# A change to a kernel

A Trainium2 kernel in raw Bass. Each change is traced through the code before it is run; then its result is given, and at the end why.

## The inputs

From the reference program:

~~~python
D_MODEL = 1024
BATCH = 1
SEQ = 256
DEPTH = 2
GRID_W = 64
CTX_LEN = 256
HEAD_DIM = 64
FOURIER_GROUPS = 4
FOURIER_GROUP_CH = 64
FOURIER_W = FOURIER_GROUPS * FOURIER_GROUP_CH
G_HEADS = 8
G_KV = 2
G_GROUP = G_HEADS // G_KV
W_HEADS = 4
W_KV = 2
W_GROUP = W_HEADS // W_KV
WINDOW = 128
Q_BLOCK = 128
N_BRANCH = 3
SPLIT_SIZES = (FOURIER_W,
               G_HEADS * HEAD_DIM, G_KV * HEAD_DIM, G_KV * HEAD_DIM,
               W_HEADS * HEAD_DIM, W_KV * HEAD_DIM, W_KV * HEAD_DIM,
               N_BRANCH * D_MODEL)
IN_W = sum(SPLIT_SIZES)
ROPE_THETA = 10000.0
N_EXPERTS = 16
CAPACITY_FACTOR = 2
EXPERT_FF = D_MODEL
EPS = 1e-6
NEG_INF = -1e30
MEM_LEN = 256
RMS_EPS = 1e-6
ROPE_THETA_2 = 500000.0
ROPE_FRACTION = 4
MOBA_HEADS = 6
MOBA_DIM = 64
MOBA_BLOCK = 256
MOBA_TOPK = 3
MOBA_Q_BLOCK = 64
DIFF_HEADS = 4
DIFF_QK_DIM = 32
DIFF_V_DIM = 64
SB_HEADS = 6
SB_DIM = 64
XATTN_HEADS = 4
XATTN_DIM = 128
MOBA_W = MOBA_HEADS * MOBA_DIM
SB_W = SB_HEADS * SB_DIM
def setup_inputs(seed=0):
    out = dict(first_inputs(seed))
    for name, value in second_inputs(seed + 1).items():
        if name != "x":
            out[name + "_2"] = value
    return out
def setup_inputs(seed=0):
    import zlib
    import numpy as np
    out = dict(_drawn_inputs(seed))
    spreads = {}
    factors = {'b_ada': 3.779,
     'norm1_g': 4.07,
     'q_norm_g': 8.0,
     'k_norm_g': 8.0,
     'sink': 8.0,
     'norm2_g': 2.988,
     'attn_norm_g_2': 3.559,
     'diff_lambda_q1_2': 4.236,
     'diff_lambda_k1_2': 4.689,
     'diff_head_norm_g_2': 8.0,
     'xattn_norm_g_2': 8.0,
     'mem_norm_g_2': 8.0,
     'final_norm_g_2': 2.734}
    for name, (base, spread) in spreads.items():
        noise = np.random.default_rng([zlib.crc32(name.encode()), seed]).standard_normal(out[name].shape)
        drawn = base * np.exp(spread * noise) if base else spread * noise
        out[name] = __import__('jax').numpy.asarray(drawn.astype(out[name].dtype))
    for name, factor in factors.items():
        out[name] = (out[name] * factor).astype(out[name].dtype)
    return out
~~~

## The kernel

This version passes the check below. Parts that the changes do not touch are left out, as marked.

~~~python
from contextlib import ExitStack
import concourse.bass as bass
from concourse import mybir
F32 = mybir.dt.float32
I32 = mybir.dt.int32
BF16 = mybir.dt.bfloat16
ALU = mybir.AluOpType
ACT = mybir.ActivationFunctionType
X_AXIS = mybir.AxisListType.X
P = 128
D = 1024
KC = D // P
SEQ = 256
# ... lines 14 to 19 left out
COL = 512
# ... lines 21 to 66 left out
def shared_signals():
# ... lines 68 to 81 left out
    for group, stages in (("att", attention), ("norm", norms), ("bank", linear)):
        total = {}
        for tag, *counts in stages:
            counts = counts[0] if len(counts) == 1 else {w: counts[0] for w in counts[1].split()}
            for what, n in counts.items():
                shared[f"{tag}_{what}"] = (f"{group}_{what}", total.get(what, 0))
# ... lines 88 to 106 left out
for bank in range(2):
    LAYER0[f"lin_mm{bank}"] = LAYER0[f"lin_rd{bank}"] = sum(b == bank for b, _ in BANK_OF.values())
# ... lines 109 to 120 left out
def build(nc, a, out, ctx):
    def sb(name, n):
        return ctx.enter_context(nc.sbuf_tensor(name, [P, n], F32))
# ... lines 124 to 140 left out
    bars = ctx.enter_context(nc.sbuf_tensor("bars", [P, 4 * P], BF16))
    unit = ctx.enter_context(nc.sbuf_tensor("unit", [P, P], BF16))
    before = sb("before", 2 * SEQ)
# ... lines 144 to 167 left out
    psum = ctx.enter_context(nc.psum_tensor("ps", [P, 8 * COL], F32))
    ps = [psum[:, i * COL:(i + 1) * COL] for i in range(8)]
# ... lines 170 to 209 left out
    BAND = [bars[:, t * P:(t + 1) * P] for t in range(2)]
    CAUSAL, STRICT = bars[:, 2 * P:3 * P], bars[:, 3 * P:4 * P]
# ... lines 212 to 313 left out
        bank, n = BANK_OF[name]
# ... lines 315 to 328 left out
    def out_ready(l, n, t, what):
        b, turn = out_turn(l, n, t)
        return at(f"out@{l}_{what}{b}", turn)
# ... lines 332 to 337 left out
    def act_root(act, tag, turn, c, width, told="sq"):
        y = st[:, RS + c.start:RS + c.stop]
        act.wait_ge(*at(f"{tag}_{told}", turn))
# ... lines 341 to 374 left out
    def pairs_pe(pe, tag, pairs):
        N = len(pairs)
        def scores(i):
# ... lines 378 to 383 left out
            if u["mask"] is not None:
                pe.wait_ge(sem("bars"), 1)
                for h in range(2):
                    mm = pe.matmul(ps[2 * (i % 2) + h][:, u["barred"]:u["barred"] + P], unit[:, :], u["mask"],
# ... lines 388 to 471 left out
    def _(sp):
# ... lines 473 to 476 left out
                sp.dma_start(slot(i)[:, c0:c0 + k * n].rearrange("p (k n) -> p k n", k=k), src
                             ).then_inc(sem(f"slab_landed{i % RING}"), 16)
        for t in range(2):
            sp.wait_ge(*at("result", t + 1))
            sp.dma_start(out[0, t * P:(t + 1) * P, :], X[:, t, :]).then_inc(sem("stored"), 16)
        sp.wait_ge(*at("stored", 32))
    @block.gpsimd
    def _(gp):
        def load(dst, src, name):
            gp.dma_start(dst, src).then_inc(sem(name), 16)
        for t in range(2):
            load(X[:, t, :], a["x"][0, t * P:(t + 1) * P, :], "ld_x")
            load(X[:, 2 + t, :], a["ctx"][0, t * P:(t + 1) * P, :], "ld_x")
        gp.wait_ge(*at("ada_mm@0", 3))
        for name, dst in (("k_before", before), ("k_rope1", rope1)):
            load(dst[:, :], a[name], "ld_const")
        load(mask[:, :], a["k_band"][:, P:3 * P], "ld_const")
        load(iota[:, :], a["k_iota"].broadcast_to([P, 32]), "ld_const")
        load(inv2[:, :], a["k_inv2"].broadcast_to([P, 8]), "ld_const")
        for l in range(DEPTH):
            for n, g in enumerate(("q_norm_g", "k_norm_g")):
                load(gains[:, (2 * l + n) * HD:(2 * l + n + 1) * HD],
                     a[g][l:l + 1, :].broadcast_to([P, HD]), "ld_const")
            load(hgain[:, l * HD:(l + 1) * HD], a["diff_head_norm_g_2"][l:l + 1, :].broadcast_to([P, HD]), "ld_const")
            load(sinks[:, l * WH:(l + 1) * WH], a["sink"][l:l + 1, :].broadcast_to([P, WH]), "ld_const")
            for n, v in enumerate(("q1", "k1", "q2", "k2")):
                load(lamb[:, (4 * l + n) * 32:(4 * l + n + 1) * 32],
                     a[f"diff_lambda_{v}_2"][l:l + 1, :].broadcast_to([P, 32]), "ld_const")
            load(WR[:, l].rearrange("p (q i) e -> p q i e", i=2), a["w_router"][l].rearrange("(q p i) e -> p q i e", p=P, i=2), "ld_const")
        for t in range(2):
            load(posi[:, t:t + 1], a["positions_2"][0, t * P:(t + 1) * P].rearrange("(p o) -> p o", o=1), "ld_const")
        for l in range(DEPTH):
            if l:
                gp.wait_ge(*at("selw@0", 8))
            load(DFT, a["k_dft"].rearrange("(t p) n -> p t n", p=P), f"ld_dft@{l}")
            load(DC, a["k_dftc"].rearrange("a p n -> p a n"), f"ld_dft@{l}")
        gp.wait_ge(*at("x_mid@1", 1))
        for t in range(2):
            load(MEM[:, t, :], a["mem_2"][0, t * P:(t + 1) * P, :], "ld_mem")
        load(FG, a["final_g"].rearrange("(o d) -> o d", o=1).broadcast_to([P, D]), "ld_b2")
        load(mask[:, 0:P], a["k_causal"][:, 0:P], "ld_b2")
        gp.wait_ge(*read("O00", 1))
        load(FG2, a["final_norm_g_2"].rearrange("(o d) -> o d", o=1).broadcast_to([P, D]), "ld_fg")
    @block.tensor
    def _(pe):
        def turn_vectors():
            pe.wait_ge(*at("ld_vec1", 16 * VEC1_LOADS))
            pe.transpose(ps[1][:, 0:64], vec1[0:64, :], ident[0:64, 0:64]).then_inc(sem("vec_turned"), 1)
            pe.wait_ge(*at("ld_vec0", 16 * VEC0_LOADS))
            for i in range(2):
                pe.transpose(ps[0][:, P + 24 * i:P + 24 * (i + 1)], PAIRED[:, i:2 * P:2], ident[0:24, 0:24])
            pe.transpose(ps[0][:, 0:P], vec0[:, :], ident[:, :]).then_inc(sem("vec_turned"), 1)
        def ada_product(n, b=6, held=False):
            l, s = divmod(n, 12)
            m = ada_place(l, s)
            i = where[("ada", l, s)]
            w = slab_view(i)
            slab_wait(pe, i)
            if n == 0:
                pe.wait_ge(*at("ct", 1))
            elif n >= ADA_LAST:
                pe.wait_ge(*at(f"ada_done@{l}", s))
            else:
                pe.wait_ge(*(at(f"ada_row@{l}", m) if m else at("ada_row@0", 12)))
            for k in range(KC):
                for j in range(4):
                    mm = pe.matmul(ps[b][32 * j:32 * j + 32, 0:P], CT[:, k, :],
                                   w[:, k, paired(j) if 6 <= s < 10 else slice(j * P, j * P + P)],
                                   start=(k == 0), stop=(k == KC - 1))
            mm.then_inc(sem(f"ada_mm@{l}"), 1)
            if not held:
                last_release(pe)
        def ada_turn(n, b=7):
            l, s = divmod(n, 12)
            m = ada_place(l, s)
            pe.wait_ge(*at(f"ada_row@{l}", m + 1))
            if n:
                pe.wait_ge(*(at(f"ada_done@{l}", m) if m else at("ada_done@0", 12)))
            pe.transpose(ps[b][:, 0:P], diag[:, (m % 2) * P:(m % 2 + 1) * P], ident[:, :]
                         ).then_inc(sem(f"ada_turned@{l}"), 1)
# ... lines 557 to 562 stand in the diff
            bank_reads[b] = (f"{tag}_read{b}", count[tag, b])
        def bank_free(b):
            if bank_reads[b] is not None:
                pe.wait_ge(*at(*bank_reads[b]))
        def n1_turn(l, t):
            b = turn_bank(t)
            pe.wait_ge(*at(f"n1@{l}_xn", t + 1))
            if t == 2:
                pe.wait_ge(*at(f"n1@{l}_ht0", 1))
                pe.wait_ge(*at(f"n1@{l}_ht1", 1))
            for k in range(KC):
                mm = pe.transpose(ps[b + k // 4][:, k % 4 * P:(k % 4 + 1) * P], XN[:, t, k * P:k * P + P], ident[:, :])
                if k % 4 == 3:
                    mm.then_inc(sem(f"n1@{l}_t{k // 4}"), 1)
        def first_turn(k, t):
            pe.wait_ge(*at("n1@0_xn", t + 1))
            b = k if k < 6 else k - 2
            mm = pe.transpose(ps[b][:, t * P:t * P + P], XN[:, t, k * P:k * P + P], ident[:, :])
            if t == 3:
                mm.then_inc(sem(f"n1@0_t{k % 2}"), 1)
        def first_part(t, k0, k1):
            i = where[("qkv", 0, 0)]
            w = slab_view(i)
            slab_wait(pe, i)
            for k in range(k0, k1):
                pe.wait_ge(*at(f"n1@0_ht{k % 2}", k // 2 + 1))
                mm = pe.matmul(ps[t][:, :], HT[:, k, t * P:t * P + P], w[:, k, :], start=(k == 0), stop=(k == KC - 1))
            if k1 == KC:
                group_done(mm, "qkv@0", t)
        def qkv_group(l, s, t):
            i = where[("qkv", l, s)]
            w = slab_view(i)
            slab_wait(pe, i)
            if l:
                pe.wait_ge(*at(f"n1@{l}_ht0", t + 1))
                pe.wait_ge(*at(f"n1@{l}_ht1", t + 1))
            c0 = SEQ if l and t >= 2 else 0
            bank_free(t)
            for k in range(KC):
                mm = pe.matmul(ps[t][:, c0:COL], HT[:, k, t * P:t * P + P], w[:, k, c0:COL],
                               start=(k == 0), stop=(k == KC - 1))
            group_done(mm, f"qkv@{l}", t)
        def gate_group(l, b, j, n):
            i = where[("gate", l, b)]
            w = slab_view(i)
            slab_wait(pe, i)
            bank_free(j)
            for k in range(KC):
                mm = pe.matmul(ps[j][:, 0:n], w[:, k, j * P:(j + 1) * P], HT[:, k, 0:n],
                               start=(k == 0), stop=(k == KC - 1))
            group_done(mm, f"gate@{l}", j)
        def branch_groups(l, half, j, tokens):
            i = where[("branch", l, half)]
            w = slab_view(i)
            slab_wait(pe, i)
            for b, (k0, k1) in enumerate(((0, 2), (2, 6), (6, 8))):
                n = (half * 4 + j) * 3 + b
                if half and j * 3 + b < 4:
                    pe.wait_ge(*at(f"gate@{l}_read{n % 4}", 6))
                elif n >= 4:
                    pe.wait_ge(*at(f"merge@{l}", n - 3))
                for k in range(k0, k1):
                    mm = pe.matmul(ps[n % 4][:, 0:tokens], w[:, k, j * P:(j + 1) * P], OT[:, k, 0:tokens],
                                   start=(k == k0), stop=(k == k1 - 1))
                mm.then_inc(sem(f"br@{l}"), 1)
        def fourier_tokens(l, n):
            s, c = n // 2, n % 2
            if n == 0:
                pe.wait_ge(*at(f"ld_dft@{l}", 32))
                for half in range(2):
                    pe.wait_ge(*at(f"n1@{l}_ht{half}", 3 if l else 4))
            for t in range(2):
                pe.wait_ge(*at(f"qkv@{l}_read{2 * s + t}", 1))
            if n:
                pe.wait_ge(*at(f"four@{l}_mid", n))
            for t in range(2):
                mm = pe.matmul(ps[4][:, :], PROJ[:, 2 * s + t, c * P:c * P + P], DFT[:, t, :],
                               start=(t == 0), stop=(t == 1))
            mm.then_inc(sem(f"four@{l}_tok"), 1)
        def fourier_channels(l, n):
# ... lines 643 to 765 left out
        def experts(l):
# ... lines 767 to 802 left out
                pe.wait_ge(*at(f"aff@{l}", turn_of(s) + 1))
                for t in range(2):
                    mm = pe.transpose(ps[2 * s + 1][0:E, t * P:t * P + P], affinities(s)[:, t, :], ident[:, :])
                mm.then_inc(sem(f"aff_turned@{l}"), 1)
            def turn_slots(s):
                pe.wait_ge(*at(f"slots@{l}", turn_of(s) + 1))
                for t in range(2):
                    mm = pe.transpose(ps[2 * s + 1][:, SEQ + t * E:SEQ + (t + 1) * E],
                                      AFFT[:, s * SEQ + t * P:s * SEQ + t * P + P], ident[0:E, 0:E])
                mm.then_inc(sem(f"slot_turned@{l}"), 1)
            done = dict(gathered=0, turned=0, scattered=0)
            def banks_free(gathers):
                pe.wait_ge(*at(f"xgt@{l}", done["gathered"] - gathers)) if done["gathered"] > gathers else None
                pe.wait_ge(*at(f"gw@{l}", done["turned"])) if done["turned"] else None
            def gather(g, s, h):
                pe.wait_ge(*at(f"sel@{l}" if g else f"sel_first@{l}", turn_of(s) + 1))
                banks_free(1)
                if done["scattered"]:
                    pe.wait_ge(*at(f"y_read@{l}", done["scattered"]))
                for kk in range(4):
                    k = 4 * h + kk
                    for t in range(2):
                        mm = pe.matmul(ps[6 + h][:, kk * P:(kk + 1) * P], XN[:, 2 * s + t, paired(k)],
                                       SEL[:, s, t, g * P:(g + 1) * P], start=(t == 0), stop=(t == 1))
                mm.then_inc(sem(f"gathered@{l}"), 1)
                done["gathered"] += 1
            def turn_weights(g, s, b):
                pe.wait_ge(*at(f"selw@{l}", done["turned"] + 1))
                banks_free(1)
                if done["scattered"]:
                    pe.wait_ge(*at(f"y_read@{l}", done["scattered"]))
                for t in range(2):
                    mm = pe.transpose(ps[b][:, t * P:t * P + P], SELW[:, s, t, :], ident[:, :])
                mm.then_inc(sem(f"gw_turned@{l}"), 1)
                done["turned"] += 1
            def scaled_rows():
                pe.wait_ge(*at("ada_done@1", (10, 12)[l]))
                for m in range(2 * ns):
                    s, half = m // 2, m % 2
                    if m >= 2:
                        pe.wait_ge(*at(f"grow@{l}_1", m - 1))
                    for j in range(4):
                        gate = MODT[:, l, 40 + 4 * half + j, s:s + 1]
                        mm = pe.matmul(ps[2 + half][:, j * P:(j + 1) * P], gate.broadcast_to([P, P]), ident[:, :],
                                       start=True, stop=True)
                    mm.then_inc(sem(f"gmm@{l}_1"), 1)
                pe.wait_ge(*at(f"grow@{l}_1", 2 * ns))
            if l == 0:
                pe.wait_ge(*at("ld_const", 16 * CONST_LOADS))
                out_group(0, 2)
                gate_rows(0, 1)
                out_group(0, 3)
                gate_rows(0, 0)
                out_group(1, 2)
                out_group(1, 3)
                out_group(0, 0)
                turn_tile(2)
                turn_tile(3)
                out_group(0, 1)
                last_release(pe)
                logits(2)
                logits(3)
                out_group(1, 0, 0, 2)
                turn_affinities(1)
                out_group(1, 0, 2, KC)
                out_group(1, 1)
                last_release(pe)
            else:
                out_group(0, 0)
                gate_rows(1, 0)
                out_group(0, 1)
                last_release(pe)
                out_group(1, 0)
                out_group(1, 1)
                last_release(pe)
            turn_tile(0)
            if l == 0:
                pe.wait_ge(*at("rexp@0", 1))
            first = (18, 22)[l]
            ada_product(first, 2)
# ... lines 883 to 889 stand in the diff
                ada_product(19, 2)
                gather(0, 1, 0)
                ada_turn(19, 2)
                gather(0, 1, 1)
                ada_product(20, 2)
                turn_slots(0)
                ada_turn(20, 2)
            else:
                turn_affinities(0)
# ... lines 899 to 905 stand in the diff
                ada_product(21, 2)
            def scatter(turn, pieces):
                banks_free(0)
                for n in pieces:
                    s, t, half = n // 4, n % 4 // 2, n % 2
                    m = turn * 4 * ns + n
                    if n % 4 == 0:
                        pe.wait_ge(*at(f"oe@{l}", (turn * 4 + 3) * ns + s + 1))
                    done["scattered"] += 1
                    if m >= 2:
                        pe.wait_ge(*at(f"y_read@{l}", m - 1))
                    pe.matmul(ps[6 + n % 2][:, :], GW[:, s, turn, t * P:(t + 1) * P],
                              OE[l][:, turn % 2, s, half * COL:(half + 1) * COL], start=True, stop=True
                              ).then_inc(sem(f"scatter@{l}"), 1)
            def turn_memory():
                pe.wait_ge(*at("mem_normed", 1))
                for n in range(4):
                    t, half = n // 2, n % 2
                    if n >= 2:
                        pe.wait_ge(*at("mem_turned_read", n - 1))
                    for k in range(4):
                        mm = pe.transpose(ps[1 + 2 * half][:, k * P:(k + 1) * P],
                                          MEM[:, t, (4 * half + k) * P:(4 * half + k + 1) * P], ident[:, :])
                    mm.then_inc(sem("mem_turned"), 1)
            for e in range(E):
                for q in range(4):
                    i = where[("expert", l, 6 * e + q)]
                    slab_wait(pe, i)
                    w = slot(i).rearrange("p (w k n) -> p w k n", w=2, k=2)
                    if q % 2 == 0 and e % 4 == 0:
                        pe.wait_ge(*at(f"xgt@{l}", (e // 4 + 1) * 2 * ns - 1 + q // 2))
                    for s in range(ns):
                        if q == 0 and e:
                            pe.wait_ge(*at(f"gu_read@{l}", (e - 1) * ns + s + 1))
                        for k in range(2):
                            for j in range(4):
                                mm = pe.matmul(ps[s][32 * j:32 * j + 32, :],
                                               XGT[:, s, 2 * q + k, e * CAP:(e + 1) * CAP],
                                               w[:, j // 2, k, (j % 2) * COL:(j % 2 + 1) * COL],
                                               start=(q == 0 and k == 0), stop=(q == 3 and k == 1))
                        if q == 3:
                            mm.then_inc(sem(f"up_done@{l}"), 1)
                    last_release(pe)
                if l == 0 and e == 0:
                    ada_turn(21, 2)
                    scaled_rows()
                if l and e == MEMORY_TURNED:
                    turn_memory()
                if l and 0 <= e - MEMORY_FROM < 8:
                    memory_groups((e - MEMORY_FROM) // 4, (e - MEMORY_FROM) % 4)
                if e >= 4:
                    scatter(e // 4 - 1, range(e % 4 * ns, (e % 4 + 1) * ns))
                for s in range(ns):
                    pe.wait_ge(*at(f"gu_read@{l}", e * ns + s + 1))
                    if e:
                        pe.wait_ge(*at(f"hid@{l}", (e - 1) * ns + s + 1))
                    for c in range(4):
                        mm = pe.transpose(ps[2 + s][:, c * P:(c + 1) * P], GU[l][:, s, c:COL:4], ident[:, :])
                    mm.then_inc(sem(f"gu_turned@{l}"), 1)
                for q in range(2):
                    i = where[("expert", l, 6 * e + 4 + q)]
                    slab_wait(pe, i)
                    w = slab_view(i, 4, D)
                    for s in range(ns):
                        if q == 0:
                            pe.wait_ge(*at(f"hid@{l}", e * ns + s + 1))
                            if e:
                                pe.wait_ge(*at(f"oe@{l}", (e - 1) * ns + s + 1))
                        for k in range(4):
                            for j in range(4):
                                mm = pe.matmul(ps[4 + s][32 * j:32 * j + 32, 0:SEQ],
                                               HE[l][:, s, k, q * CAP:(q + 1) * CAP],
                                               w[:, k, j * SEQ:(j + 1) * SEQ],
                                               start=(q == 0 and k == 0), stop=(q == 1 and k == 3))
                        if q == 1:
                            mm.then_inc(sem(f"down@{l}"), 1)
                    last_release(pe)
                    if q == 0 and e < 12:
                        for s, h in gather_pieces(l, e % 4):
                            gather(e // 4 + 1, s, h)
# ... lines 986 to 1012 left out
        def block2(l):
# ... lines 1014 to 1045 left out
            def scores(i):
# ... lines 1047 to 1052 left out
                pe.wait_ge(sem("bars"), 3)
                for t in range(2):
# ... lines 1055 to 1058 left out
                    for h in range(n):
                        mm = pe.matmul(ps[2 + h][:, c1 - P:c1], unit[:, :], barred, start=False, stop=True)
# ... lines 1061 to 1068 left out
                        mm = pe.transpose(ps[6 + h][:, c * P:c * P + P], p[:, c * P:c * P + P], ident[:, :])
                mm.then_inc(sem(f"unit_turned@{l}"), 1)
            def values(i):
                kind, u = UNITS[i]
                for name in {"diff": ("G40", "G41"), "stick": ("V60", "V61", "V70", "V71"),
                             "moba": ("G10", "G11", "V20", "V21")}[kind]:
                    pe.wait_ge(*read(name, l))
                pe.wait_ge(*at(f"unit_pt@{l}", i + 1))
                if i >= 2:
                    pe.wait_ge(*at(f"unit_read@{l}", i - 1))
                v0 = {"diff": 1664, "stick": 2176, "moba": 768}[kind] + P * u
                o, pt = ps[4 + i % 2], PT2[i % 2].rearrange("p (h n) -> p h n", h=2)
                for h in range(2):
                    v = [PROJ2[:, j, v0 + 64 * h:v0 + 64 * h + 64] for j in range(2)]
                    if kind == "diff":
                        pe.matmul(o[:, 64 * h:64 * h + 64], pt[:, h, 0:P], v[0], start=True, stop=True)
                        for j in range(2):
                            mm = pe.matmul(o[:, P + 64 * h:P + 64 * h + 64], pt[:, h, (1 + j) * P:(2 + j) * P], v[j],
                                           start=(j == 0), stop=(j == 1))
                if kind != "diff":
                    for j in range(2):
                        for h in range(2):
                            v = PROJ2[:, j, v0 + 64 * h:v0 + 64 * h + 64]
                            mm = pe.matmul(o[64 * h:64 * h + 64, j * P:SEQ], v, pt[:, h, 2 * j * P:(2 + j) * P],
                                           start=(j == 0), stop=(j == 1))
                mm.then_inc(sem(f"unit_o@{l}"), 1)
            def cross_queries(t):
                i = where[("xq", l, 0)]
                w = slab_view(i)
                slab_wait(pe, i)
                fill(f"Q{t}", lambda b: [pe.matmul(ps[b][:, c * P:(c + 1) * P], w[:, k, c * P:(c + 1) * P],
                                                   HT2[:, k, t * P:t * P + P], start=(k == 0), stop=(k == KC - 1))
                                         for c in range(4) for k in range(KC)])
            def cross_scores(t):
                pe.wait_ge(*read(f"Q{t}", l))
                if t == 0:
                    pe.wait_ge(*at("mem_side_read", 16))
                for h in range(4):
                    mm = pe.matmul(ps[2 + h // 2][:, h % 2 * SEQ:(h % 2 + 1) * SEQ], QKT2[:, 10 + h, t * P:t * P + P],
                                   XK[l][:, h, :], start=True, stop=True)
                mm.then_inc(sem(f"unit_scores@{l}"), 1)
            def cross_turn(t):
                pe.wait_ge(*at(f"unit_ready@{l}", 9 + t))
                pe.wait_ge(*at(f"unit_pt@{l}", 8 + t))
                for h in range(4):
                    for c in range(2):
                        mm = pe.transpose(ps[6 + h // 2][:, (h % 2 * 2 + c) * P:(h % 2 * 2 + c + 1) * P],
                                          probs2(8 + t, h)[:, c * P:c * P + P], ident[:, :])
                mm.then_inc(sem(f"unit_turned@{l}"), 1)
            def cross_values(t):
                pe.wait_ge(*at(f"unit_pt@{l}", 9 + t))
                pe.wait_ge(*at(f"unit_read@{l}", 7 + t))
                for h in range(4):
                    for c in range(2):
                        mm = pe.matmul(ps[4 + t][:, h * P:(h + 1) * P], XV[l][:, c, P * h:P * h + P],
                                       PTX[t][:, (2 * h + c) * P:(2 * h + c + 1) * P], start=(c == 0), stop=(c == 1))
                mm.then_inc(sem(f"unit_o@{l}"), 1)
            def cross_out(t):
                i = where[("xo", l, 0)]
                w = slab_view(i, 4, D)
                slab_wait(pe, i)
                pe.wait_ge(*at(f"unit_read@{l}", 9 + t))
                for half in range(2):
                    if t == 0:
                        fill(f"X{half}0", lambda b: [pe.matmul(ps[b][:, :], XOT[:, k, 0:P],
                                                               w[:, k, half * COL:(half + 1) * COL],
                                                               start=(k == 0), stop=(k == 3)) for k in range(4)])
                    else:
                        for k in range(4):
                            mm = pe.matmul(ps[2 + half][:, :], XOT[:, k, P:2 * P], w[:, k, half * COL:(half + 1) * COL],
                                           start=(k == 0), stop=(k == 3))
                        mm.then_inc(sem(f"xo_mm@{l}"), 1)
            def out_rows(n, t):
                i = where[("out2", l, n)]
                w = slab_view(i)
                slab_wait(pe, i)
                def mms(b):
                    for q, k in enumerate((3, 4, 0, 1, 2, 5, 6, 7)):
                        if k >= 5 and (n, t) == (0, 0):
                            pe.wait_ge(*at(f"unit_read@{l}", k + 1))
# ... lines 1149 to 1156 stand in the diff
            turn_tile(f"n3@{l}", 1, XN2)
            rows("G40", "in2", 4, 0, HT2)
            tile_ready(f"n3@{l}", 1)
            rows("G31", "in2", 3, 1, HT2)
            last_release(pe)
            rows("G41", "in2", 4, 1, HT2)
            last_release(pe)
            rows("G00", "in2", 0, 0, HT2)
            pe.wait_ge(*at(f"rope_diff@{l}", 2))
            turn_qk("QA", 1152, 1408)
            scores(0)
            turn_qk("QB", 1280, 1536)
            rows("G01", "in2", 0, 1, HT2)
            last_release(pe)
            turn(0)
            scores(1)
            rows("G10", "in2", 1, 0, HT2)
            turn(1)
            values(0)
            rows("G11", "in2", 1, 1, HT2)
            last_release(pe)
            for t in range(2):
                rows(f"V2{t}", "in2", 2, t, HT2, 0, P)
            values(1)
            columns("H0", "in2", 2, 1, HT2)
            pe.wait_ge(*at(f"rope_moba@{l}", 2))
            turn_qk("QM0", 0, 384)
            scores(2)
            turn_qk("QM1", P, 384 + P)
            turn_qk("QM2", 2 * P, 384 + 2 * P)
            columns("H1", "in2", 2, 2, HT2)
            columns("H2", "in2", 2, 3, HT2)
            last_release(pe)
            turn(2)
            scores(3)
            columns("S0", "in2", 5, 0, HT2)
            columns("S1", "in2", 5, 1, HT2)
            turn(3)
            values(2)
            scores(4)
            columns("S2", "in2", 5, 2, HT2)
            columns("S3", "in2", 5, 3, HT2)
            last_release(pe)
            turn(4)
            values(3)
            scores(5)
            columns("S4", "in2", 6, 0, HT2)
            columns("S5", "in2", 6, 1, HT2)
            rows("V60", "in2", 6, 0, HT2, SEQ, COL)
            turn(5)
            values(4)
            scores(6)
            rows("V61", "in2", 6, 1, HT2, SEQ, COL)
            last_release(pe)
            for t in range(2):
                rows(f"V7{t}", "in2", 7, t, HT2, 0, P)
            columns("H3", "in2", 7, 1, HT2)
            turn(6)
            values(5)
            scores(7)
            pe.wait_ge(*at(f"diff_merged@{l}", 1))
            for u in range(2):
                fill(f"D{u}", lambda b: [pe.transpose(ps[b][:, t * P:t * P + P], DO[:, t, P * u:P * u + P], ident[:, :])
                                         for t in range(2)])
            columns("H4", "in2", 7, 2, HT2)
            columns("H5", "in2", 7, 3, HT2)
            last_release(pe)
            turn(7)
            values(6)
            values(7)
            for u in range(2):
                pe.wait_ge(*read(f"D{u}", l))
            out_rows(0, 0)
            out_rows(1, 0)
            out_rows(0, 1)
            last_release(pe)
            out_rows(1, 1)
            last_release(pe)
            pe.wait_ge(*at(f"n4@{l}_xn", 1))
            turn_tile(f"n4@{l}", 0, XN4)
# ... lines 1237 to 1259 left out
    def _(act):
# ... lines 1261 to 1663 left out
    def _(dve):
# ... lines 1665 to 1744 left out
        def mixer(l):
# ... lines 1746 to 1783 left out
            if l == 0:
                dve.wait_ge(*at("ld_const", 16 * CONST_LOADS))
                link(dve.tensor_scalar(nsink[:, :], sinks[:, :], -1.0, None, ALU.mult))
                dve.tensor_copy(unit[:, :], ident[:, :])
                dve.tensor_copy(bars[:, 0:2 * P], mask[:, :]).then_inc(sem("bars"), 1)
# ... lines 1789 to 2053 left out
        def block2_tables():
# ... lines 2055 to 2085 left out
            dve.tensor_scalar(STRICT, before[:, 0:P], 1.0, -NEG, ALU.subtract, ALU.mult).then_inc(sem("bars"), 1)
# ... lines 2087 to 2091 left out
        def block2(l):
# ... lines 2093 to 2227 left out
            if l == 0:
                dve.wait_ge(*at("ld_b2", 32))
                dve.tensor_copy(CAUSAL, mask[:, 0:P]).then_inc(sem("bars"), 1)
# ... lines 2231 to 2347 left out
    before = (t[None, :] < t[:, None])
# ... lines 2349 to 2386 left out
~~~

## The check

Each version is built for the chip and then run in the instruction-level simulator with its race detector on. The run must end, and the outputs must be finite and agree with the reference within bounds. A version can fail by a data race, a semaphore race, a deadlock, NaN or inf, wrong values, a read of memory that it has not written, or a refusal by the build. The simulator fills memory that was never written with NaN and refuses most reads of bytes that still belong to an earlier tile. The race detector takes semaphore waits and drains, with what follows from them, as order. Queue order serves between TensorE's matmuls and transposes, except in the row-tile case below; on another engine it does not order a compute instruction's write after an earlier compute instruction's read, whatever the distance. It also counts as data races, when nothing orders them, two engines on one PSUM bank and 32-partition quadrant, reads included; two matmuls from different row tiles of one tiling mode into one bank and quadrant; and two Pool instructions in which different Q7 cores both read or both write the same 16 partitions, the cores being counted from each operand's start partition. A wait on an engine's compute instruction covers its earlier compute instructions. Most reads of SBUF or PSUM bytes last written under another tensor's name are refused, padding included.

## Change 1, to the kernel above

~~~diff
--- before.py
+++ after.py
@@ -557,6 +557,9 @@
         count, bank_reads = {}, [None] * 4
         def last_release(pe):
             pe.drain().then_inc(slab_used, 1)
+        def keep_warm(b, n):
+            for _ in range(n):
+                pe.matmul(ps[b][:, SEQ:COL], unit[:, :], bars[:, 0:SEQ], start=True, stop=True)
         def group_done(mm, tag, b):
             mm.then_inc(sem(f"{tag}_mm{b}"), 1)
             count[tag, b] = count.get((tag, b), 0) + 1
@@ -883,7 +886,9 @@
             logits(0)
             turn_tile(1)
             ada_turn(first, 2)
+            keep_warm((2, 3)[l], (24, 10)[l])
             logits(1)
+            keep_warm((2, 3)[l], 10)
             if l == 0:
                 turn_slots(1)
                 turn_affinities(0)
@@ -899,7 +904,9 @@
                 ada_product(23, 2)
                 ada_turn(23, 2)
                 scaled_rows()
+                keep_warm(3, 8)
                 turn_slots(0)
+                keep_warm(3, 6)
             gather(0, 0, 0)
             gather(0, 0, 1)
             if l == 0:
@@ -1149,8 +1156,11 @@
                         yield pe.matmul(ps[b][:, :], OT2[:, k, t * P:t * P + P], w[:, k, :],
                                         start=(q == 0), stop=(q == KC - 1))
                 fill(f"O{n}{t}", mms)
+            if l == 0:
+                keep_warm(7, 45)
             pe.wait_ge(*at(f"n3@{l}_xn", 1))
             turn_tile(f"n3@{l}", 0, XN2)
+            keep_warm(7, 14)
             tile_ready(f"n3@{l}", 0)
             rows("G30", "in2", 3, 0, HT2)
             pe.wait_ge(*at(f"n3@{l}_xn", 2))
~~~

### Trace

1. Hunks in order.
   - Hunk 1 adds `keep_warm(b, n)`: n matmuls with stationary `unit` and moving `bars[:, 0:SEQ]`, writing `ps[b][:, SEQ:COL]` on all 128 partitions, with `start=True`. It has no wait and no increment.
   - Hunk 2, in `experts(l)`: after `ada_turn(first, 2)`, 24 matmuls into bank 2 (l=0) or 10 into bank 3 (l=1). After `logits(1)`, 10 more into the same bank.
   - Hunk 3, l=1 only: bank 3, 8 matmuls after `scaled_rows()` and 6 after `turn_slots(0)`.
   - Hunk 4, in `block2(l)`: bank 7, 45 matmuls at l=0 before the `n3` wait, and 14 after `turn_tile` at both layers.

2. Operands. `unit` is BF16 [128,128] and `bars[:, 0:256]` is BF16 [128,256]. The output is fp32, 256 columns inside one 512-column bank, from partition 0. The shapes are legal for TensorE: K=128, M=128, N=256.

3. Are the operand bytes written before the first read? DVE issues `dve.tensor_copy(unit[:, :], ident[:, :])` and then `dve.tensor_copy(bars[:, 0:2 * P], mask[:, :]).then_inc(sem("bars"), 1)`. In `pairs_pe`, PE does `pe.wait_ge(sem("bars"), 1)` for a masked pair, and attention feeds the experts of layer 0. The caller order is in omitted lines, but `out_group` in `experts` consumes mixer results. A wait on the second copy covers the first.
   Later writes go to CAUSAL and STRICT, columns 256 to 511 of `bars`, and so are disjoint from 0 to 255. This suspicion closes. The product is identity times band values, and nothing printed reads it.

4. Hunk 2 at l=0, with real numbers. `first = (18, 22)[0]` = 18, so `ada_turn(18, 2)` has l=1, s=6 inside the helper. It waits for `ada_row@1` and for an earlier `ada_done`, then issues `pe.transpose(ps[b][:, 0:P], ...)` with b=2 and increments `ada_turned@1`. The transpose covers columns 0 to 127 of bank 2 on all four quadrants.
   The consumer is in omitted lines. The transpose can leave PSUM only through VectorE or ScalarE, and the code names that step's completion `ada_done`. The consumer can read bank 2 only after `ada_turned` rises.

5. Next on PE comes `keep_warm((2, 3)[l], (24, 10)[l])`, which is `keep_warm(2, 24)`. Its first matmul writes columns 256 to 511 of bank 2 on partitions 0 to 127.
   Does anything order it after the consumer's read? Between the transpose and the matmul PE executes no wait, since `keep_warm` contains only the matmul. The wait inside `ada_turn` precedes the transpose, so it concerns an earlier turn and not the read of turn 18.
   The reader's own wait on `ada_turned` orders it after the transpose only; the 24 matmuls increment nothing that it could wait on. The two accesses are unordered.

6. Do the disjoint columns save it? The Trainium skill's PSUM page says a collision is by bank and 32-partition quadrant, and that disjoint columns of one bank still collide between a TensorE write and another engine's read. The check counts the same pair as a data race. The columns differ, but the bank and all four quadrants are shared.

7. What protected the bank before? The next printed user of bank 2 is `ada_product(19, 2)`. In that helper a wait on `ada_row` or on `ada_done` precedes the matmuls; for n at or above ADA_LAST it is `pe.wait_ge(*at(f"ada_done@{l}", s))`. That wait lies after both new bursts, so it cannot cover them. A wait in the omitted body of `logits(1)` could cover only the second burst, never the first 24.

8. Hunk 2 at l=1. `ada_turn(22, 2)` uses bank 2 and the burst uses bank 3, so that pair is separate. Earlier users of bank 3 there lie partly in omitted lines, so this stays undecided.

9. Hunk 3. `scaled_rows()` ends with `pe.wait_ge(*at(f"grow@{l}_1", 2 * ns))`, which covers all reads of its banks 2 and 3, so the burst of 8 is behind those reads. `turn_slots(0)` writes `ps[1]`, so the 6 matmuls in bank 3 meet no new reader from it.

10. Hunk 4. Bank 7 is used by `scatter` (`ps[6 + n % 2]`) and read under `y_read`. Whether the last `y_read` is waited for before the 45 matmuls at l=0 is in omitted lines, so no finding is claimed. The 14 matmuls come after the `n3@{l}_xn` wait; the banks of `turn_tile` there are not printed.

11. Weighing. The first fault met is in `experts(0)`: the 24 matmuls into bank 2 directly behind the transpose whose result another engine still has to read from bank 2. No wait orders them on any schedule, so the race detector should report it before any wrong value matters. The live columns 0 to 127 are not overwritten and no semaphore changes, so neither a deadlock nor a semaphore race is expected. The forecast is a data race by PSUM bank conflict.

Verdict before the run: it fails with a data race (chance of passing: 6 in 100).

### Result

The version failed with a data race.

~~~text
PsumBankConflict: PSUM bank conflict (core 0): Activation READ(ps) and the earlier PE WRITE(ps) both use PSUM bank 2, partitions 0-31, and nothing orders them: the earlier instruction is PE instruction #1565 and engine Activation is only synchronized with PE instructions through #1545.
Prior Instruction I-2824 :  PE Matmult out=[dt.float32@ps_set+1280:[[4096, 128], [1, 256]]] in=[dt.bfloat16@bars_set:[[512, 128], [1, 256]], dt.bfloat16@unit_set:[[128, 128], [1, 128]]] start_tensor_calc=True stop_tensor_calc=True tile_size=(128, 128) tile_position=(0, 0) 
Current Instruction I-10764 : ACT Activation wait:S[ada_turned]>=19 out=[dt.float32@modt_set+144:[[192, 128], [1, 2]]] in=[dt.float32@ps_set+1024:[[4096, 128], [1, 2]], dt.float32@vec0t_set+88:[[128, 128], [1, 1]], 1, 0] func=ActivationFunctionType.Identity 
~~~

## Trying a fix

Step 5 found it: ACT's Activation, waiting only for ada_turned >= 19, reads bank 2 at ps offset 1024, while PE #1565 is a `keep_warm(2, 24)` matmul at offset 1280, beyond ACT's #1545. PE must wait for turn 18's `ada_done`. `keep_warm(7, 45)` likely repeats the slip against the last `scatter` read.

~~~diff
--- before.py
+++ after.py
@@ -887,4 +887,6 @@
             turn_tile(1)
             ada_turn(first, 2)
+            if l == 0:
+                pe.wait_ge(*at("ada_done@1", 7))
             keep_warm((2, 3)[l], (24, 10)[l])
             logits(1)
@@ -1158,4 +1160,5 @@
                 fill(f"O{n}{t}", mms)
             if l == 0:
+                pe.wait_ge(*at("y_read@1", 16))
                 keep_warm(7, 45)
             pe.wait_ge(*at(f"n3@{l}_xn", 1))
~~~

Turn 18 has s = 6, so count 7 of `ada_done@1` marks its read done, and both bank 2 bursts follow it. ACT reached that read within the first burst, so it hardly needs `logits(1)` first. The count 16 assumes four pieces in each of four scatter turns at layer 1; another total could deadlock. The banks of the `n3` `turn_tile` are left out, so `keep_warm(7, 14)` may still conflict. Chance of passing: 70 in 100.

The patched version passed the check.

The run confirms that `ada_done@1` at 7 cures the fault without a deadlock, and the patched version was not run on a chip. PE now waits for ACT's read before the burst, so that overlap is given up. The `y_read@1` wait at 16 rests on left-out lines: the only run shown without it reported the bank 2 fault and says nothing of bank 7, so it may be more order than needed. All bursts stay, in their banks.

## Why change 1 failed

The rule is the PSUM page's of the Trainium skill, and the check states it too: two engines on one bank and quadrant collide even in disjoint columns, unless something orders them.

In the kernel before the change none of these bursts exist. The next printed bank 2 writer, `ada_product(19, 2)`, waits on `ada_done` or `ada_row` first. By the skill page a chip suffers too when the accesses overlap, with `PSUM_COLLISION` and mostly wrong data read; not run.

The trace in hindsight. Steps 5 and 6 decided it and hold. The message names ScalarE as the reader that step 4 left open between VectorE and ScalarE. Step 4 rested on a left-out consumer, step 7, for the second burst alone, on the left-out `logits(1)`, and step 3 on the left-out callers. The layer 1 doubt of step 8 is settled for the simulator: the patched version keeps those bursts in bank 3 and passes. So is step 10 for the 14 matmuls, which stay in bank 7. For the 45 it is not settled, since the patched version puts a wait on `y_read@1` in front of them.

To carry over. When filler matmuls are added behind a transpose or matmul, find the engine that still has to read that PSUM bank and quadrant, and a PE wait before the filler that, directly or through other waits, orders the filler after that read; unused columns of the same bank and quadrant give no protection.
